# A change to a kernel

A Trainium2 kernel in Tile for eight cores. Each change is traced through the code before it is run; then its result is given, and at the end why.

## The inputs

From the reference program:

~~~python
D_MODEL = 1024
BATCH = 1
SEQ = 512
DEPTH = 2
N_MIXERS = 4
RMS_EPS = 1e-6
LN_EPS = 1e-5
SSD_EXPAND = 2
SSD_D_INNER = SSD_EXPAND * D_MODEL
SSD_HEAD_DIM = 64
SSD_N_HEADS = SSD_D_INNER // SSD_HEAD_DIM
SSD_N_GROUPS = 8
SSD_HEADS_PER_GROUP = SSD_N_HEADS // SSD_N_GROUPS
SSD_D_STATE = 128
SSD_CONV = 4
SSD_CHUNK = 128
SSD_BC_DIM = SSD_N_GROUPS * SSD_D_STATE
SSD_CONV_DIM = SSD_D_INNER + 2 * SSD_BC_DIM
SSD_IN_DIM = SSD_D_INNER + SSD_CONV_DIM + SSD_N_HEADS
CONF_WIDTH = D_MODEL
CONF_KERNEL = 31
LRU_WIDTH = 1280
LRU_BLOCK = 256
LRU_N_BLOCKS = LRU_WIDTH // LRU_BLOCK
LRU_CONV = 4
LRU_C = 8.0
SGU_CHUNK = 128
SGU_FFN = 4 * D_MODEL
SGU_HALF = SGU_FFN // 2
SGU_GROUPS = 8
SGU_GROUP_DIM = SGU_HALF // SGU_GROUPS
FFN_HIDDEN = 2816
FFN_CONV = 3
kernel_name = 'hybrid_interleaved_ssd_conformer_rglru_gmlp'
_first_inputs = setup_float32
_narrow_inputs = setup_float32
~~~

The reference program's inputs, by name, type and shape, before any split over the cores:

~~~text
x: bfloat16 [1, 512, 1024]
norm_mix: bfloat16 [2, 1024]
norm_ffn: bfloat16 [2, 1024]
norm_final: bfloat16 [1024]
a_in_proj: bfloat16 [1, 1024, 6176]
a_conv_w: bfloat16 [1, 4, 4096]
a_conv_b: bfloat16 [1, 4096]
a_dt_bias: bfloat16 [1, 32]
a_log: bfloat16 [1, 32]
a_d_skip: bfloat16 [1, 32]
a_norm: bfloat16 [1, 2048]
a_out_proj: bfloat16 [1, 2048, 1024]
b_pw1_w: bfloat16 [1, 1024, 2048]
b_pw1_b: bfloat16 [1, 2048]
b_dw_w: bfloat16 [1, 31, 1024]
b_dw_b: bfloat16 [1, 1024]
b_ln_g: bfloat16 [1, 1024]
b_ln_b: bfloat16 [1, 1024]
b_pw2_w: bfloat16 [1, 1024, 1024]
b_pw2_b: bfloat16 [1, 1024]
c_in_w: bfloat16 [0, 1024, 2560]
c_in_b: bfloat16 [0, 2560]
c_conv_w: bfloat16 [0, 4, 1280]
c_conv_b: bfloat16 [0, 1280]
c_ga_w: bfloat16 [0, 5, 256, 256]
c_ga_b: bfloat16 [0, 5, 256]
c_gx_w: bfloat16 [0, 5, 256, 256]
c_gx_b: bfloat16 [0, 5, 256]
c_lambda: bfloat16 [0, 1280]
c_out_w: bfloat16 [0, 1280, 1024]
c_out_b: bfloat16 [0, 1024]
d_in_w: bfloat16 [0, 1024, 4096]
d_in_b: bfloat16 [0, 4096]
d_ln_g: bfloat16 [0, 2048]
d_ln_b: bfloat16 [0, 2048]
d_sp_w: bfloat16 [0, 8, 128, 128]
d_sp_b: bfloat16 [0, 8, 128]
d_out_w: bfloat16 [0, 2048, 1024]
d_out_b: bfloat16 [0, 1024]
f_up_w: bfloat16 [2, 1024, 5632]
f_conv_w: bfloat16 [2, 3, 5632]
f_conv_b: bfloat16 [2, 5632]
f_down_w: bfloat16 [2, 2816, 1024]
~~~

## The kernel

This version passes the check below. Parts that the changes do not touch are left out, as marked.

~~~python
from concourse import mybir
import concourse.bass as bass
A = mybir.AluOpType
F = mybir.ActivationFunctionType
MESH = ("core_a", "core_b", "hbm")
def input_shard_spec():
    return {
        "a_out_proj": (None, MESH, None),
        "f_down_w": (None, MESH, None),
        "a_dt_bias": (None, MESH),
        "a_log": (None, MESH),
        "a_d_skip": (None, MESH),
        "a_norm": (None, MESH),
        "b_dw_w": (None, None, MESH),
        "b_dw_b": (None, MESH),
    }
def kernel(tc, ins, outs):
    nc = tc.nc
    bf, f32 = mybir.dt.bfloat16, mybir.dt.float32
    V, S, G, T = nc.vector, nc.scalar, nc.gpsimd, nc.tensor
    ds = bass.ds
    out = outs[0]
    GRP = [list(range(8))]
    W = 256
    x = ins["x"][0]
    pid = nc.partition_id()
    with tc.sbuf_pool(name="wp", bufs=1) as wp, tc.sbuf_pool(name="tp", bufs=2) as tp, \
            tc.psum_pool(name="pm", bufs=7) as pm, tc.psum_pool(name="pk", bufs=1) as pk, tc.manual_schedule():
        def wt(name, shape, dt=bf, tag=None):
            return wp.tile(shape, dt, name=name, tag=tag or name)
        def mm_ps():
            return pm.tile([128, 512], f32, name="mm")
        def sm_ps():
            return pm.tile([128, 512], f32, name="mm")
        def tr_ps():
            return pm.tile([128, 1024], bf, name="mm")
        def bc(ap, shape):
            return ap.to_broadcast(shape)
        xall = wt("xall", [128, 4, 1024], tag="shA")
        xt = [xall[:, i, :] for i in range(4)]
        xo = wt("xo", [64, 1024])
        nm_nat = wt("nm_nat", [10, 128])
        gbc = wt("gbc", [128, 1024])
        cv_nat = wt("cv_nat", [5, 512])
        p_nat = wt("p_nat", [82, 128])
        f_nat = wt("f_nat", [16, 352])
        al = wt("al", [128, 4])
        dtb = wt("dtb", [128, 4])
# ... lines 49 to 55 left out
        w_up = [[wt(f"w_up0{v}", [128, 8, 352]) for v in range(2)], None]
        w_dn = [wt("w_dn0", [128, 3, 1024]), None]
        w_p2 = wt("w_p2", [128, 8, 1024])
        ident = wt("ident", [128, 128])
# ... lines 60 to 63 left out
        U = wt("U", [128, 128])
        mneg = wt("mneg", [128, 128])
        mhalf = wt("mhalf", [128, 4], f32)
        V.memset(ones[:], 1.0)
        G.affine_select(out=ident[:], in_=ones[:, 0:128], pattern=[[-1, 128]], compare_op=A.is_equal,
                        fill=0.0, base=0, channel_multiplier=1)
        V.memset(onesf[:], 1.0)
        V.memset(mhalf[:], -0.5)
        G.affine_select(out=U[:], in_=ones[:, 0:128], pattern=[[1, 128]], compare_op=A.is_ge,
                        fill=0.0, base=0, channel_multiplier=-1)
        V.memset(oinv[:], 1.0 / 1024.0)
        Q = nc.sync
        ip = ins["a_in_proj"][0]
        cw, cb_ = ins["a_conv_w"][0], ins["a_conv_b"]
        def wload(q, dst, src, c0, n):
            return q.dma_start(out=dst, in_=src[:, ds(c0, n)].rearrange("(t p) c -> p t c", p=128))
        for i in range(4):
            Q.dma_start(out=xt[i], in_=x[128 * i:128 * i + 128, :])
        S.dma_start(out=gbc[:], in_=ins["norm_mix"][0].partition_broadcast(128))
        G.dma_start(out=dtb[:], in_=ins["a_dt_bias"][0].partition_broadcast(128))
        G.dma_start(out=al[:], in_=ins["a_log"][0].partition_broadcast(128))
        G.dma_start(out=cv_nat[0:4, 256:384], in_=cw[:, ds(pid * 128 + 2048, 128)])
        G.dma_start(out=cv_nat[0:4, 384:512], in_=cw[:, ds(pid * 128 + 3072, 128)])
        G.dma_start(out=cv_nat[0:4, 0:256], in_=cw[:, ds(pid * 256, 256)])
# ... lines 88 to 90 left out
        Q.dma_start(out=cv_nat[4:5, 0:256], in_=cb_[:, ds(pid * 256, 256)])
        Q.dma_start(out=cv_nat[4:5, 256:384], in_=cb_[:, ds(pid * 128 + 2048, 128)])
        Q.dma_start(out=cv_nat[4:5, 384:512], in_=cb_[:, ds(pid * 128 + 3072, 128)])
        wload(Q, w_x[:], ip, pid * 256 + 2048, 256)
        wload(Q, w_z[:], ip, pid * 256, 256)
        Q.dma_start(out=dk[:], in_=ins["a_d_skip"][0].partition_broadcast(128))
        Q.dma_start(out=nm_nat[0:8, :], in_=ins["norm_mix"][1].rearrange("(t p) -> t p", p=128))
        Q.dma_start(out=nm_nat[8:10, :], in_=ins["a_norm"][0].rearrange("(r p) -> r p", p=128))
        Q.dma_start(out=w_o[:], in_=ins["a_out_proj"][0].rearrange("(t p) c -> p t c", p=128))
        for b in range(2):
            Q.dma_start(out=xo[32 * b:32 * b + 32, :], in_=x[ds(pid * 32 + 256 * b, 32), :])
        def fcol(l, v, k):
            return 6 * v + 3 * l + k if k < 3 else 12 + 2 * v + l
        def ffn_loads(l):
            fu, fd = ins["f_up_w"][l], ins["f_down_w"][l]
            for v in range(2):
                wload(Q, w_up[l][v][:], fu, pid * 352 + 2816 * v, 352)
            Q.dma_start(out=w_dn[l][:, 0:2, :], in_=fd[0:256, :].rearrange("(t p) c -> p t c", p=128))
            Q.dma_start(out=w_dn[l][0:96, 2, :], in_=fd[256:352, :])
# ... lines 110 to 114 left out
        Q.dma_start(out=p_nat[0:16, :], in_=ins["norm_ffn"].rearrange("l (t p) -> (l t) p", p=128))
        Q.dma_start(out=p_nat[16:24, :], in_=ins["norm_final"].rearrange("(t p) -> t p", p=128))
        Q.dma_start(out=p_nat[24:32, :], in_=ins["b_pw2_b"][0].rearrange("(t p) -> t p", p=128))
        Q.dma_start(out=p_nat[32:40, :], in_=ins["b_ln_g"][0].rearrange("(t p) -> t p", p=128))
        Q.dma_start(out=p_nat[40:48, :], in_=ins["b_ln_b"][0].rearrange("(t p) -> t p", p=128))
        Q.dma_start(out=p_nat[48:50, :], in_=ins["b_pw1_b"][0].rearrange("(v c) -> v c", v=2)[:, ds(pid * 128, 128)])
        Q.dma_start(out=p_nat[50:81, :], in_=ins["b_dw_w"][0])
        Q.dma_start(out=p_nat[81:82, :], in_=ins["b_dw_b"][:, :])
        Q.dma_start(out=w_p2[:], in_=ins["b_pw2_w"][0].rearrange("(t p) c -> p t c", p=128))
        NE = 9
        ex = {}
        for b in range(2):
            ex["ys", b] = wt(f"r_ys{b}", [128, 8, 9, 32])
            ex["u1", b] = wt(f"r_u1{b}", [128, 8, 256])
            ex["f1", b] = wt(f"r_f1{b}", [128, 8, 256])
            ex["u2", b] = wt(f"r_u2{b}", [128, 8, 256])
            ex["cf", b] = wt(f"r_cf{b}", [128, 8, 32])
        bufs = list(ex.values())
        for b in range(2):
            ex["u3", b] = ex["u1", b]
            ex["f2", b] = ex["f1", b]
            ex["o", b] = ex["u2", b]
        keys = list(ex)
        with tc.collective(replica_groups=GRP, shared_outs=[t_[:] for t_ in bufs], sems=len(keys)) as cc:
            sem = {k: cc.sems[i] for i, k in enumerate(keys)}
            def ag(key, src):
                n = cc.remote_dma_broadcast_einops(ex[key][:], src, remote_sem=sem[key], repeat="R p f -> S p R f")
                cc.wait_inc(sem[key], n, acquire=[ex[key][:]])
            def a2a(key, src):
                o = ex[key][:]
                if len(o.shape) == 4:
                    o = o.rearrange("p r a b -> p r (a b)")
                    src = src.rearrange("p s a b -> p s (a b)")
                n = cc.remote_dma_broadcast_einops(o, src, remote_sem=sem[key], rearrange="R p S f -> S p R f")
                cc.wait_inc(sem[key], n, acquire=[ex[key][:]])
            keep = pk.tile([128, 512], f32, name="keep")
            def warm(n):
                for _ in range(n):
                    T.matmul(keep[:], lhsT=ident[:], rhs=ones[:], start=True, stop=True)
            def run(main, *sides, every=1):
                sides = list(sides)
                for i, _ in enumerate(main):
                    if i % every == every - 1:
                        for sd_ in sides:
                            next(sd_, None)
                for sd_ in sides:
                    for _ in sd_:
                        pass
            def chain(*gens):
                for g_ in gens:
                    yield from g_
            def sums(p, lhs):
                for i, l_ in enumerate(lhs):
                    T.matmul(p[0:32, 0:1], lhsT=l_, rhs=ones[:, 0:1], start=(i == 0), stop=(i == len(lhs) - 1))
            def rstd_diag(p, scale, eps):
                v = tp.tile([32, 1], f32, name="rv")
                V.tensor_scalar(v[:], p[0:32, 0:1], scale, eps, A.mult, A.add)
                r = tp.tile([32, 1], f32, name="rr")
                G.tensor_tensor(r[:], v[:], mhalf[0:32, 0:1], A.pow)
                d_ = tp.tile([32, 32], f32, name="rd")
                V.tensor_scalar(d_[:], identf[:], r[:], None, A.mult)
                return d_
            def spread(p, d_):
                T.matmul(p[:, 32:64], lhsT=onesf[:], rhs=d_[:], start=True, stop=True)
                return p[:, 32:64]
            def k8(t_):
                return t_.rearrange("p (k e) -> p k e", k=8)
            def norm_steps(b, gcol, finish):
                sq = tp.tile([128, 8, 32], bf, name="nsq")
                S.activation(sq[:], h[b][:], F.Square)
                hg = tp.tile([128, 8, 32], f32, name="hg")
                G.tensor_tensor(hg[:], h[b][:], bc(gcol.unsqueeze(2), [128, 8, 32]), A.mult)
                yield
                p = sm_ps()
                sums(p, [sq[:, k, :] for k in range(8)])
                d_ = rstd_diag(p, 1.0 / 1024.0, 1e-6)
                yield
                r = spread(p, d_)
                u = tp.tile([128, 8, 32], bf, name="nu")
                V.tensor_tensor(u[:], hg[:], bc(r.unsqueeze(1), [128, 8, 32]), A.mult)
                finish(u)
                yield
            def send_u(key):
                def f(u):
                    ag(key, u[:].rearrange("p k e -> p (k e)"))
                return f
            def reduce8(key, n):
                p = sm_ps()
                rc = ex[key]
                for r in range(8):
                    src = rc[:, r].rearrange("p a e -> p (a e)")[:, 0:n] if len(rc.shape) == 4 else rc[:, r, :]
                    T.matmul(p[:, 0:n], lhsT=ident[:], rhs=src, start=(r == 0), stop=(r == 7))
                return p
            def uview(key):
                return ex[key][:].rearrange("p r (k e) -> p r k e", k=8)
            def resid_steps(key, b, gcol, finish):
                p = reduce8((key, b), 256)
                V.tensor_tensor(h[b][:], k8(p[:, 0:256]), h[b][:], A.add)
                yield from norm_steps(b, gcol, finish)
            def ssd_resid_steps(b):
                p = reduce8(("ys", b), 256)
                q = sm_ps()
                sums(q, [ex["ys", b][:, i, 8, :] for i in range(8)])
                yt = tp.tile([128, 8, 32], f32, name="yt")
                S.activation(yt[:], k8(p[:, 0:256]), F.Copy)
                d_ = rstd_diag(q, 1.0 / 2048.0, 1e-6)
                yield
                r = spread(q, d_)
                yt2 = tp.tile([128, 8, 32], f32, name="yt2")
                V.tensor_tensor(yt2[:], yt[:], bc(r.unsqueeze(1), [128, 8, 32]), A.mult)
                V.tensor_tensor(h[b][:], h[b][:], yt2[:], A.add)
                yield from norm_steps(b, g_ffn[0], send_u(("u1", b)))
            S.preload_act_table_set("natural_log_exp_and_others")
            u0all = wt("u0all", [128, 2, 8, 256], tag="shC")
            u0 = [u0all[:, b] for b in range(2)]
            ss0 = [wt(f"ss0{b}", [128, 2], f32) for b in range(2)]
# ... lines 231 to 237 left out
            def rstd0(b):
                v0 = tp.tile([128, 2], f32, name="v0")
                V.tensor_scalar(v0[:], ss0[b][:], 1.0 / 1024.0, 1e-6, A.mult, A.add)
                G.tensor_tensor(r0[b][:], v0[:], mhalf[:, 0:2], A.pow)
            def scale_g(i):
                V.tensor_tensor(xt[i], xt[i], gbc[:], A.mult)
# ... lines 244 to 274 left out
            def in_pair(b, i0):
                p = mm_ps()
                for e in range(2):
                    for k in range(8):
                        T.matmul(p[:, W * e:W * e + W], lhsT=wsel[i0 + e](k), rhs=u0[b][:, k, :], start=(k == 0), stop=(k == 7))
                V.tensor_copy(rawt[:, i0:i0 + 2, 3 + W * b:3 + W * b + W], p[:].rearrange("p (e t) -> p e t", e=2))
# ... lines 281 to 313 left out
            V.scalar_tensor_tensor(dts[:], dv[:], 0.0, dl[:], A.max, A.add)
            dA = wt("dA", [128, 4, 4], f32)
            V.scalar_tensor_tensor(dA[:], dts[:], -1.0, bc(ea[:].unsqueeze(1), [128, 4, 4]), A.mult, A.mult)
            dh = wt("dh", [128, 16])
            V.tensor_copy(dh[:], dA[:].rearrange("p c j -> p (c j)"))
            dlo = wt("dlo", [128, 16])
            V.tensor_tensor(dlo[:], dA[:].rearrange("p c j -> p (c j)"), dh[:], A.subtract)
            in_pair(0, 2)
            nacs = wt("nacs", [128, 16], f32)
            Eall = wt("Eall", [128, 4, 4, 128], tag="shD")
            Ee = [Eall[:, c] for c in range(4)]
            Ll = [wt(f"Ll{c}", [128, 4, 128]) for c in range(4)]
            def decay(c):
                R = mm_ps()
                for j in range(4):
                    q = 4 * c + j
                    T.matmul(R[:, 128 * j:128 * j + 128], lhsT=bc(dh[:, q:q + 1], [128, 128]), rhs=U[:], start=True, stop=False)
                    T.matmul(R[:, 128 * j:128 * j + 128], lhsT=bc(dlo[:, q:q + 1], [128, 128]), rhs=U[:], start=False, stop=True)
                Rv = R[:].rearrange("p (j t) -> p j t", j=4)
                Rm = tp.tile([128, 4, 128], f32, name="Rm")
                for j in range(4):
                    V.scalar_tensor_tensor(Rm[:, j, :], Rv[:, j, :], nacs[:, 4 * c + j:4 * c + j + 1], mneg[:], A.add, A.add)
                if c > 0:
                    S.activation(Ee[c], Rv, F.Exp)
                S.activation(Ll[c][:], Rm[:], F.Exp)
            pac = sm_ps()
            T.matmul(pac[:, 0:16], lhsT=U[:], rhs=dh[:], start=True, stop=False)
            T.matmul(pac[:, 0:16], lhsT=U[:], rhs=dlo[:], start=False, stop=True)
            V.tensor_scalar(nacs[:], pac[:, 0:16], -1.0, None, A.mult)
            decay(0)
            decay(1)
# ... lines 345 to 362 left out
            def z_pair(b):
                p = mm_ps()
                for i in range(2):
                    for k in range(8):
                        T.matmul(p[:, W * i:W * i + W], lhsT=w_z[:, k, 128 * i:128 * i + 128], rhs=u0[b][:, k, :], start=(k == 0), stop=(k == 7))
                S.activation(zs[b][:], p[:].rearrange("p (e t) -> p e t", e=2), F.Silu)
# ... lines 369 to 377 left out
            def core_a(c):
                b, cs = c // 2, slice(128 * (c % 2), 128 * (c % 2) + 128)
                BT, CT = act[2][b][:, cs], act[3][b][:, cs]
                pcb = sm_ps()
                T.matmul(pcb[:, 0:128], lhsT=BT, rhs=CT, start=True, stop=True)
                ptx = tr_ps()
                if c < 3:
                    T.transpose(ptx[:, 256:384], BT, ident[:])
                T.transpose(ptx[:, 0:128], act[0][b][:, cs], ident[:])
                T.transpose(ptx[:, 128:256], act[1][b][:, cs], ident[:])
                cbm = tp.tile([128, 128], bf, name="cbm")
                S.activation(cbm[:], pcb[:, 0:128], F.Copy)
                M = tp.tile([128, 4, 128], bf, name="M")
                V.tensor_tensor(M[:], Ll[c][:], bc(cbm[:].unsqueeze(1), [128, 4, 128]), A.mult)
                xd = tp.tile([128, 4, 64], bf, name="xd")
                V.tensor_tensor(xd[:], ptx[:, 0:256].rearrange("p (j e) -> p j e", j=4),
                                bc(dts[:, c, :].unsqueeze(2), [128, 4, 64]), A.mult)
                CE = Bn = xw = None
                if c < 3:
                    Bn = tp.tile([128, 128], bf, name="Bn")
                    S.activation(Bn[:], ptx[:, 256:384], F.Copy)
                    xw = tp.tile([128, 4, 64], bf, name="xw")
                    V.tensor_tensor(xw[:], xd[:], bc(Ll[c][:, :, 127:128], [128, 4, 64]), A.mult)
                if c > 0:
                    CE = tp.tile([128, 4, 128], bf, name="CE")
                    V.tensor_tensor(CE[:], Ee[c], bc(CT.unsqueeze(1), [128, 4, 128]), A.mult)
                state[c] = (M, xd, CE, Bn, xw)
            def core_s(c):
# ... lines 406 to 409 left out
                Sb = tp.tile([128, 4, 64], bf, name="Sb")
# ... lines 411 to 413 left out
                else:
                    sd_ = tp.tile([128, 4, 64], f32, name="sd")
# ... lines 416 to 420 left out
            def core_y(c, pyv):
                cs = slice(128 * (c % 2), 128 * (c % 2) + 128)
                M, xd, CE, Bn, xw = state[c]
                for j in range(4):
                    o = pyv[64 * (j % 2):64 * (j % 2) + 64, j // 2, cs]
                    T.matmul(o, lhsT=xd[:, j, :], rhs=M[:, j, :], start=True, stop=(c == 0))
                    if c > 0:
                        T.matmul(o, lhsT=state["S", c][:, j, :], rhs=CE[:, j, :], start=False, stop=True)
            def y_out(b, pyv):
                snd = wt(f"s_ys{b}", [128, 8, 9, 32], tag=f"snd{b}")
                yg, sq = [], []
                for i in range(2):
                    yd = tp.tile([128, W], bf, name="yd")
                    V.scalar_tensor_tensor(yd[:], act[i][b][:], Dc[:, i:i + 1], pyv[:, i, :], A.mult, A.add)
                    g_ = tp.tile([128, W], bf, name=f"yg{i}")
                    V.tensor_tensor(g_[:], yd[:], zs[b][:, i, :], A.mult)
                    q_ = tp.tile([128, W], bf, name=f"ysq{i}")
                    S.activation(q_[:], g_[:], F.Square)
                    yg.append(g_)
                    sq.append(q_)
                yield
                G.tensor_tensor(snd[:, :, 8, :], sq[0][:].rearrange("p (s e) -> p s e", s=8),
                                sq[1][:].rearrange("p (s e) -> p s e", s=8), A.add)
                for d2 in range(4):
                    p = mm_ps()
                    for e in range(2):
                        d = 2 * d2 + e
                        for t in range(2):
                            T.matmul(p[:, W * e:W * e + W], lhsT=w_o[:, t, 128 * d:128 * d + 128], rhs=yg[t][:], start=(t == 0), stop=(t == 1))
                    o = snd[:, :, 2 * d2:2 * d2 + 2, :].rearrange("p s d e -> p d s e")
                    i_ = p[:].rearrange("p (d s e) -> p d s e", d=2, s=8)
                    if d2 % 2 == 0:
                        S.activation(o, i_, F.Copy)
                    else:
                        V.tensor_copy(o, i_)
                    if d2 == 3:
                        a2a(("ys", b), snd[:])
                    yield
            core_a(0)
            core_a(1)
            z_pair(0)
            py0 = mm_ps()
# ... lines 463 to 467 left out
            core_s(1)
            yo = y_out(0, pyv0)
            next(yo)
            conv_pair(1, 0)
            for _ in yo:
                pass
            core_a(2)
            core_a(3)
            z_pair(1)
            pc = wt("pc", [128, 82], f32)
            t2 = tr_ps()
            T.transpose(t2[:, 0:82], p_nat[:], ident[0:82, 0:82])
            V.tensor_copy(pc[:], t2[:, 0:82])
            fc = wt("fc", [128, 3, 16], f32)
            t3 = tr_ps()
            for m in range(3):
                mp = 128 if m < 2 else 96
                T.transpose(t3[0:mp, 16 * m:16 * m + 16], f_nat[:, 128 * m:128 * m + mp], ident[0:16, 0:16])
            V.tensor_copy(fc[:, 0:2, :], t3[:, 0:32].rearrange("p (m k) -> p m k", m=2))
# ... lines 487 to 491 left out
            for k in range(8):
                T.transpose(t4[:, 64 * k:64 * k + 64], xo[:, 128 * k:128 * k + 128], ident[0:64, 0:64])
            for b in range(2):
                V.tensor_copy(h[b][:], t4[:, 0:512].rearrange("p (k s) -> p k s", k=8)[:, :, 32 * b:32 * b + 32])
            py1 = mm_ps()
            pyv1 = py1[:].rearrange("p (a t) -> p a t", a=2)
            core_s(2)
            core_y(2, pyv1)
            core_y(3, pyv1)
            fdg = [wt(f"fdgd{l}", [128, 3, 3, 128], tag=f"fdg{l}") for l in range(2)]
            def make_fdg(l):
                for m in range(3):
                    mp = 128 if m < 2 else 96
                    V.tensor_tensor(fdg[l][0:mp, m], bc(ident[0:mp, :].unsqueeze(1), [mp, 3, 128]),
                                    bc(fc[0:mp, m, fcol(l, 0, 0):fcol(l, 0, 0) + 3].unsqueeze(2), [mp, 3, 128]), A.mult)
            run(y_out(1, pyv1), ssd_resid_steps(0))
            make_fdg(0)
            w_p1 = wt("w_p1", [128, 2, 8, 128], tag="shD")
            w_p1a, w_p1g = w_p1[:, 0], w_p1[:, 1]
            p1 = ins["b_pw1_w"][0]
            wload(nc.sync, w_p1a, p1, pid * 128, 128)
            wload(nc.sync, w_p1g, p1, pid * 128 + 1024, 128)
            w_up[1] = [wt(f"w_up1{v}", [128, 8, 352], tag=f"shB{v}") for v in range(2)]
            w_dn[1] = wt("w_dn1", [128, 3, 1024], tag="shA")
            ffn_loads(1)
            frs = {}
            def ffn_steps(l, ukey, fkey, b):
                if b == 0:
                    frs[l] = [wt(f"fr{l}{m}", [128, 2, 2 + 512], tag=f"fr{m}") for m in range(3)]
                    for m in range(3):
                        G.memset(frs[l][m][:, :, 0:2], 0.0)
                fr = frs[l]
                uv = uview((ukey, b))
                res = [None] * 3
                val = [None] * 3
                def col(m, v, k):
                    mp = 128 if m < 2 else 96
                    return fc[0:mp, m, fcol(l, v, k):fcol(l, v, k) + 1]
                def up(m):
                    mp = 128 if m < 2 else 96
                    p = mm_ps()
                    for v in range(2):
                        if v == 1 and m > 0:
                            gate(m - 1)
                        po = p[0:mp, W * v:W * v + W].rearrange("p (r e) -> p r e", r=8)
                        for k in range(8):
                            T.matmul(po, lhsT=w_up[l][v][:, k, 128 * m:128 * m + mp], rhs=uv[:, :, k, :], start=(k == 0), stop=(k == 7))
                        yield
                    S.activation(fr[m][0:mp, :, 2 + W * b:2 + W * b + W], p[0:mp, :].rearrange("p (v t) -> p v t", v=2), F.Copy)
                    rr = fr[m][0:mp, 1, :]
                    a0 = tp.tile([128, W], bf, name="fa0")
                    V.tensor_scalar(a0[0:mp, :], rr[:, 2 + W * b:2 + W * b + W], col(m, 1, 2), col(m, 1, 3), A.mult, A.add)
                    a1 = tp.tile([128, W], bf, name="fa1")
                    V.scalar_tensor_tensor(a1[0:mp, :], rr[:, 1 + W * b:1 + W * b + W], col(m, 1, 1), a0[0:mp, :], A.mult, A.add)
                    a2 = tp.tile([128, W], bf, name="fa2")
                    V.scalar_tensor_tensor(a2[0:mp, :], rr[:, W * b:W * b + W], col(m, 1, 0), a1[0:mp, :], A.mult, A.add)
                    val[m] = a2
                def gate(m):
                    mp = 128 if m < 2 else 96
                    pq = mm_ps()
                    for k in range(3):
                        T.matmul(pq[0:mp, 0:W], lhsT=fdg[l][0:mp, m, k, 0:mp], rhs=fr[m][0:mp, 0, W * b + k:W * b + k + W], start=(k == 0), stop=(k == 2))
                    sg = tp.tile([128, W], bf, name="fsg")
                    S.activation(sg[0:mp, :], pq[0:mp, 0:W], F.Silu, bias=col(m, 0, 3))
                    av = tp.tile([128, W], bf, name=f"fav{m}")
                    V.tensor_tensor(av[0:mp, :], sg[0:mp, :], val[m][0:mp, :], A.mult)
                    res[m] = av
# ... lines 559 to 577 left out
                for d2 in range(4):
# ... lines 579 to 583 left out
                    else:
                        V.tensor_copy(o, i_)
                a2a((fkey, b), snd[:].rearrange("p s d e -> p s (d e)"))
                yield
            dwd = wt("dwd", [128, 31, 128], tag="shC")
            def dwd_steps():
                yield
                make_fdg(1)
                yield
                for k0 in range(0, 31, 4):
                    for k in range(k0, min(k0 + 4, 31)):
                        V.tensor_scalar(dwd[:, k, :], ident[:], pc[:, 50 + k:51 + k], None, A.mult)
                    yield
            def u2_send(b):
                def f(u):
                    send_u(("u2", b))(u)
                    G.tensor_tensor(h[b][:], h[b][:], bc(p2b.unsqueeze(2), [128, 8, 32]), A.add)
                return f
            warm(9)
            run(ffn_steps(0, "u1", "f1", 0), ssd_resid_steps(1), dwd_steps())
            run(ffn_steps(0, "u1", "f1", 1), chain(iter([None] * 2), resid_steps("f1", 0, gn[:, 0:8], u2_send(0))))
            hb = wt("hb", [128, 1], f32)
            V.tensor_scalar(hb[:], pc[:, 49:50], 0.5, None, A.mult)
            gl = wt("gl", [128, 30 + 512])
            G.memset(gl[:, 0:30], 0.0)
            def conf_steps(b):
                uv = uview(("u2", b))
                for v, w_ in ((0, w_p1g), (1, w_p1a)):
                    p = mm_ps()
                    po = p[:, 0:W].rearrange("p (r e) -> p r e", r=8)
                    for k in range(8):
                        T.matmul(po, lhsT=w_[:, k, :], rhs=uv[:, :, k, :], start=(k == 0), stop=(k == 7))
                    if v == 0:
                        th = tp.tile([128, W], bf, name="th")
                        S.activation(th[:], p[:, 0:W], F.Tanh, bias=hb[:], scale=0.5)
                        sg = tp.tile([128, W], bf, name="csg")
                        V.tensor_scalar(sg[:], th[:], 0.5, 0.5, A.mult, A.add)
                    else:
                        V.scalar_tensor_tensor(gl[:, 30 + W * b:30 + W * b + W], p[:, 0:W], pc[:, 48:49], sg[:], A.add, A.mult)
                    yield
                q = mm_ps()
                for k in range(31):
                    T.matmul(q[:, 0:W], lhsT=dwd[:, k, :], rhs=gl[:, W * b + k:W * b + k + W], start=(k == 0), stop=(k == 30))
                    if k % 8 == 7:
                        yield
                cs_ = wt(f"s_cf{b}", [128, 8, 32])
                S.activation(cs_[:].rearrange("p s e -> p (s e)"), q[:, 0:W], F.Identity, bias=pc[:, 81:82])
                a2a(("cf", b), cs_[:])
                yield
            def ln_steps(b):
                rc = ex["cf", b]
                pmn = sm_ps()
                for k in range(8):
                    T.matmul(pmn[:, 0:32], lhsT=oinv[:], rhs=rc[:, k, :], start=(k == 0), stop=(k == 7))
                xc = tp.tile([128, 8, 32], f32, name="xc")
                V.scalar_tensor_tensor(xc[:], bc(pmn[:, 0:32].unsqueeze(1), [128, 8, 32]), -1.0, rc[:], A.mult, A.add)
                sq = tp.tile([128, 8, 32], bf, name="nsq")
                S.activation(sq[:], xc[:], F.Square)
                xg = tp.tile([128, 8, 32], f32, name="hg")
                G.tensor_tensor(xg[:], xc[:], bc(lng.unsqueeze(2), [128, 8, 32]), A.mult)
                yield
                q = sm_ps()
                sums(q, [sq[:, k, :] for k in range(8)])
                d_ = rstd_diag(q, 1.0 / 1024.0, 1e-5)
                yield
                r = spread(q, d_)
                xr = tp.tile([128, 8, 32], f32, name="xr")
                V.tensor_tensor(xr[:], xg[:], bc(r.unsqueeze(1), [128, 8, 32]), A.mult)
                xb = tp.tile([128, 8, 32], f32, name="xb")
                V.tensor_tensor(xb[:], xr[:], bc(lnb.unsqueeze(2), [128, 8, 32]), A.add)
                si = tp.tile([128, 8, 32], bf, name="si")
                S.activation(si[:], xb[:], F.Silu)
                yield
                p = mm_ps()
                for d in range(8):
                    for k in range(8):
                        T.matmul(p[:, 32 * d:32 * d + 32], lhsT=w_p2[:, k, 128 * d:128 * d + 128], rhs=si[:, k, :], start=(k == 0), stop=(k == 7))
                V.tensor_tensor(h[b][:], k8(p[:, 0:256]), h[b][:], A.add)
                yield from norm_steps(b, g_ffn[1], send_u(("u3", b)))
            run(conf_steps(0), chain(iter([None]), resid_steps("f1", 1, gn[:, 0:8], u2_send(1))))
            run(conf_steps(1), chain(iter([None]), ln_steps(0)))
            warm(9)
            run(ffn_steps(1, "u3", "f2", 0), ln_steps(1))
            def out_send(b):
                def f(u):
                    pt_ = tr_ps()
                    for k in range(8):
                        T.transpose(pt_[32 * (k // 2):32 * (k // 2) + 32, 128 * (k % 2):128 * (k % 2) + 128], u[:, k, :], ident[:])
                    so = wt(f"s_o{b}", [128, 256])
                    V.tensor_copy(so[:], pt_[:, 0:256])
                    ag(("o", b), so[:])
                return f
            run(ffn_steps(1, "u3", "f2", 1), chain(iter([None] * 2), resid_steps("f2", 0, g_fin, out_send(0))))
            warm(9)
            for _ in resid_steps("f2", 1, g_fin, out_send(1)):
                pass
        for b in range(2):
            for q in range(4):
# ... lines 682 to 685 left out
~~~

## The check

Each version is built for the chip and then run in the instruction-level simulator with its race detector on. The run must end, and the outputs must be finite and agree with the reference within bounds. A version can fail by a data race, a semaphore race, a deadlock, NaN or inf, wrong values, a read of memory that it has not written, or a refusal by the build. The simulator fills memory that was never written with NaN and refuses most reads of bytes that still belong to an earlier tile. Tile gives a tile its slot at its first write; tiles of one tag take their slots in the order in which the code first writes them, while other ready work may be reordered; a deadlock over slots is found when the kernel is built. The race detector takes semaphore waits and drains, with what follows from them, as order. Queue order serves between TensorE's matmuls and transposes, except in the row-tile case below; on another engine it does not order a compute instruction's write after an earlier compute instruction's read, whatever the distance. It also counts as data races, when nothing orders them, two engines on one PSUM bank and 32-partition quadrant, reads included; two matmuls from different row tiles of one tiling mode into one bank and quadrant; and two Pool instructions in which different Q7 cores both read or both write the same 16 partitions, the cores being counted from each operand's start partition. A wait on an engine's compute instruction covers its earlier compute instructions. Most reads of SBUF or PSUM bytes last written under another tensor's name are refused, padding included.

## Change 1, to the kernel above

~~~diff
--- before.py
+++ after.py
@@ -42,7 +42,7 @@
         nm_nat = wt("nm_nat", [10, 128])
         gbc = wt("gbc", [128, 1024])
         cv_nat = wt("cv_nat", [5, 512])
-        p_nat = wt("p_nat", [82, 128])
+        p_nat = wt("p_nat", [83, 128])
         f_nat = wt("f_nat", [16, 352])
         al = wt("al", [128, 4])
         dtb = wt("dtb", [128, 4])
@@ -67,6 +67,7 @@
         V.memset(ones[:], 1.0)
         G.affine_select(out=ident[:], in_=ones[:, 0:128], pattern=[[-1, 128]], compare_op=A.is_equal,
                         fill=0.0, base=0, channel_multiplier=1)
+        V.memset(p_nat[:], 0.0)
         V.memset(onesf[:], 1.0)
         V.memset(mhalf[:], -0.5)
         G.affine_select(out=U[:], in_=ones[:, 0:128], pattern=[[1, 128]], compare_op=A.is_ge,
@@ -119,12 +120,14 @@
         Q.dma_start(out=p_nat[40:48, :], in_=ins["b_ln_b"][0].rearrange("(t p) -> t p", p=128))
         Q.dma_start(out=p_nat[48:50, :], in_=ins["b_pw1_b"][0].rearrange("(v c) -> v c", v=2)[:, ds(pid * 128, 128)])
         Q.dma_start(out=p_nat[50:81, :], in_=ins["b_dw_w"][0])
-        Q.dma_start(out=p_nat[81:82, :], in_=ins["b_dw_b"][:, :])
+        Q.dma_start(out=p_nat[82:83, :], in_=ins["b_dw_b"][:, :])
         Q.dma_start(out=w_p2[:], in_=ins["b_pw2_w"][0].rearrange("(t p) c -> p t c", p=128))
         NE = 9
         ex = {}
         for b in range(2):
-            ex["ys", b] = wt(f"r_ys{b}", [128, 8, 9, 32])
+            ex["ys", b] = wt(f"r_ys{b}", [128, 8, 256])
+            ex["sq", b] = wt(f"r_sq{b}", [128, 8, 32])
+            ex["r1", b] = wt(f"r_r1{b}", [128, 8, 32], f32)
             ex["u1", b] = wt(f"r_u1{b}", [128, 8, 256])
             ex["f1", b] = wt(f"r_f1{b}", [128, 8, 256])
             ex["u2", b] = wt(f"r_u2{b}", [128, 8, 256])
@@ -134,6 +137,7 @@
             ex["u3", b] = ex["u1", b]
             ex["f2", b] = ex["f1", b]
             ex["o", b] = ex["u2", b]
+            ex["r3", b] = ex["r1", b]
         keys = list(ex)
         with tc.collective(replica_groups=GRP, shared_outs=[t_[:] for t_ in bufs], sems=len(keys)) as cc:
             sem = {k: cc.sems[i] for i, k in enumerate(keys)}
@@ -142,9 +146,6 @@
                 cc.wait_inc(sem[key], n, acquire=[ex[key][:]])
             def a2a(key, src):
                 o = ex[key][:]
-                if len(o.shape) == 4:
-                    o = o.rearrange("p r a b -> p r (a b)")
-                    src = src.rearrange("p s a b -> p s (a b)")
                 n = cc.remote_dma_broadcast_einops(o, src, remote_sem=sem[key], rearrange="R p S f -> S p R f")
                 cc.wait_inc(sem[key], n, acquire=[ex[key][:]])
             keep = pk.tile([128, 512], f32, name="keep")
@@ -198,12 +199,27 @@
                 def f(u):
                     ag(key, u[:].rearrange("p k e -> p (k e)"))
                 return f
+            def norm_late_steps(b, gcol, ukey, rkey):
+                u = tp.tile([128, 8, 32], bf, name="nu")
+                V.tensor_tensor(u[:], h[b][:], bc(gcol.unsqueeze(2), [128, 8, 32]), A.mult)
+                ag((ukey, b), u[:].rearrange("p k e -> p (k e)"))
+                sq = tp.tile([128, 8, 32], bf, name="nsq")
+                S.activation(sq[:], h[b][:], F.Square)
+                yield
+                p = sm_ps()
+                sums(p, [sq[:, k, :] for k in range(8)])
+                d_ = rstd_diag(p, 1.0 / 1024.0, 1e-6)
+                yield
+                r = spread(p, d_)
+                rs = tp.tile([128, 32], f32, name="nrs")
+                V.tensor_copy(rs[:], r)
+                ag((rkey, b), rs[:])
+                yield
             def reduce8(key, n):
                 p = sm_ps()
                 rc = ex[key]
                 for r in range(8):
-                    src = rc[:, r].rearrange("p a e -> p (a e)")[:, 0:n] if len(rc.shape) == 4 else rc[:, r, :]
-                    T.matmul(p[:, 0:n], lhsT=ident[:], rhs=src, start=(r == 0), stop=(r == 7))
+                    T.matmul(p[:, 0:n], lhsT=ident[:], rhs=rc[:, r, :], start=(r == 0), stop=(r == 7))
                 return p
             def uview(key):
                 return ex[key][:].rearrange("p r (k e) -> p r k e", k=8)
@@ -211,19 +227,22 @@
                 p = reduce8((key, b), 256)
                 V.tensor_tensor(h[b][:], k8(p[:, 0:256]), h[b][:], A.add)
                 yield from norm_steps(b, gcol, finish)
+            rsy = {}
+            def ssd_rstd_steps(b):
+                q = sm_ps()
+                sums(q, [ex["sq", b][:, i, :] for i in range(8)])
+                d_ = rstd_diag(q, 1.0 / 2048.0, 1e-6)
+                yield
+                r = spread(q, d_)
+                rsy[b] = tp.tile([128, 32], f32, name="rsy")
+                V.tensor_copy(rsy[b][:], r)
+                yield
             def ssd_resid_steps(b):
                 p = reduce8(("ys", b), 256)
-                q = sm_ps()
-                sums(q, [ex["ys", b][:, i, 8, :] for i in range(8)])
-                yt = tp.tile([128, 8, 32], f32, name="yt")
-                S.activation(yt[:], k8(p[:, 0:256]), F.Copy)
-                d_ = rstd_diag(q, 1.0 / 2048.0, 1e-6)
-                yield
-                r = spread(q, d_)
                 yt2 = tp.tile([128, 8, 32], f32, name="yt2")
-                V.tensor_tensor(yt2[:], yt[:], bc(r.unsqueeze(1), [128, 8, 32]), A.mult)
+                V.tensor_tensor(yt2[:], k8(p[:, 0:256]), bc(rsy[b][:].unsqueeze(1), [128, 8, 32]), A.mult)
                 V.tensor_tensor(h[b][:], h[b][:], yt2[:], A.add)
-                yield from norm_steps(b, g_ffn[0], send_u(("u1", b)))
+                yield from norm_late_steps(b, g_ffn[0], "u1", "r1")
             S.preload_act_table_set("natural_log_exp_and_others")
             u0all = wt("u0all", [128, 2, 8, 256], tag="shC")
             u0 = [u0all[:, b] for b in range(2)]
@@ -316,8 +335,6 @@
             V.scalar_tensor_tensor(dA[:], dts[:], -1.0, bc(ea[:].unsqueeze(1), [128, 4, 4]), A.mult, A.mult)
             dh = wt("dh", [128, 16])
             V.tensor_copy(dh[:], dA[:].rearrange("p c j -> p (c j)"))
-            dlo = wt("dlo", [128, 16])
-            V.tensor_tensor(dlo[:], dA[:].rearrange("p c j -> p (c j)"), dh[:], A.subtract)
             in_pair(0, 2)
             nacs = wt("nacs", [128, 16], f32)
             Eall = wt("Eall", [128, 4, 4, 128], tag="shD")
@@ -327,8 +344,7 @@
                 R = mm_ps()
                 for j in range(4):
                     q = 4 * c + j
-                    T.matmul(R[:, 128 * j:128 * j + 128], lhsT=bc(dh[:, q:q + 1], [128, 128]), rhs=U[:], start=True, stop=False)
-                    T.matmul(R[:, 128 * j:128 * j + 128], lhsT=bc(dlo[:, q:q + 1], [128, 128]), rhs=U[:], start=False, stop=True)
+                    T.matmul(R[:, 128 * j:128 * j + 128], lhsT=bc(dh[:, q:q + 1], [128, 128]), rhs=U[:], start=True, stop=True)
                 Rv = R[:].rearrange("p (j t) -> p j t", j=4)
                 Rm = tp.tile([128, 4, 128], f32, name="Rm")
                 for j in range(4):
@@ -337,8 +353,7 @@
                     S.activation(Ee[c], Rv, F.Exp)
                 S.activation(Ll[c][:], Rm[:], F.Exp)
             pac = sm_ps()
-            T.matmul(pac[:, 0:16], lhsT=U[:], rhs=dh[:], start=True, stop=False)
-            T.matmul(pac[:, 0:16], lhsT=U[:], rhs=dlo[:], start=False, stop=True)
+            T.matmul(pac[:, 0:16], lhsT=U[:], rhs=dh[:], start=True, stop=True)
             V.tensor_scalar(nacs[:], pac[:, 0:16], -1.0, None, A.mult)
             decay(0)
             decay(1)
@@ -427,7 +442,7 @@
                     if c > 0:
                         T.matmul(o, lhsT=state["S", c][:, j, :], rhs=CE[:, j, :], start=False, stop=True)
             def y_out(b, pyv):
-                snd = wt(f"s_ys{b}", [128, 8, 9, 32], tag=f"snd{b}")
+                snd = wt(f"s_ys{b}", [128, 8, 8, 32], tag=f"snd{b}")
                 yg, sq = [], []
                 for i in range(2):
                     yd = tp.tile([128, W], bf, name="yd")
@@ -438,9 +453,10 @@
                     S.activation(q_[:], g_[:], F.Square)
                     yg.append(g_)
                     sq.append(q_)
-                yield
-                G.tensor_tensor(snd[:, :, 8, :], sq[0][:].rearrange("p (s e) -> p s e", s=8),
-                                sq[1][:].rearrange("p (s e) -> p s e", s=8), A.add)
+                sqs = tp.tile([128, W], bf, name="sqs")
+                V.tensor_tensor(sqs[:], sq[0][:], sq[1][:], A.add)
+                a2a(("sq", b), sqs[:].rearrange("p (s e) -> p s e", s=8))
+                yield
                 for d2 in range(4):
                     p = mm_ps()
                     for e in range(2):
@@ -454,7 +470,7 @@
                     else:
                         V.tensor_copy(o, i_)
                     if d2 == 3:
-                        a2a(("ys", b), snd[:])
+                        a2a(("ys", b), snd[:].rearrange("p s d e -> p s (d e)"))
                     yield
             core_a(0)
             core_a(1)
@@ -469,15 +485,17 @@
             yo = y_out(0, pyv0)
             next(yo)
             conv_pair(1, 0)
+            core_a(2)
             for _ in yo:
                 pass
-            core_a(2)
             core_a(3)
+            yr = ssd_rstd_steps(0)
+            next(yr)
             z_pair(1)
-            pc = wt("pc", [128, 82], f32)
+            pc = wt("pc", [128, 83], f32)
             t2 = tr_ps()
-            T.transpose(t2[:, 0:82], p_nat[:], ident[0:82, 0:82])
-            V.tensor_copy(pc[:], t2[:, 0:82])
+            T.transpose(t2[:, 0:83], p_nat[:], ident[0:83, 0:83])
+            V.tensor_copy(pc[:], t2[:, 0:83])
             fc = wt("fc", [128, 3, 16], f32)
             t3 = tr_ps()
             for m in range(3):
@@ -493,10 +511,13 @@
                 T.transpose(t4[:, 64 * k:64 * k + 64], xo[:, 128 * k:128 * k + 128], ident[0:64, 0:64])
             for b in range(2):
                 V.tensor_copy(h[b][:], t4[:, 0:512].rearrange("p (k s) -> p k s", k=8)[:, :, 32 * b:32 * b + 32])
+            next(yr)
             py1 = mm_ps()
             pyv1 = py1[:].rearrange("p (a t) -> p a t", a=2)
             core_s(2)
             core_y(2, pyv1)
+            rs0 = ssd_resid_steps(0)
+            next(rs0)
             core_y(3, pyv1)
             fdg = [wt(f"fdgd{l}", [128, 3, 3, 128], tag=f"fdg{l}") for l in range(2)]
             def make_fdg(l):
@@ -504,8 +525,16 @@
                     mp = 128 if m < 2 else 96
                     V.tensor_tensor(fdg[l][0:mp, m], bc(ident[0:mp, :].unsqueeze(1), [mp, 3, 128]),
                                     bc(fc[0:mp, m, fcol(l, 0, 0):fcol(l, 0, 0) + 3].unsqueeze(2), [mp, 3, 128]), A.mult)
-            run(y_out(1, pyv1), ssd_resid_steps(0))
+            yo = y_out(1, pyv1)
+            next(yo)
+            next(rs0)
+            next(yo)
+            next(yo)
             make_fdg(0)
+            for _ in rs0:
+                pass
+            for _ in yo:
+                pass
             w_p1 = wt("w_p1", [128, 2, 8, 128], tag="shD")
             w_p1a, w_p1g = w_p1[:, 0], w_p1[:, 1]
             p1 = ins["b_pw1_w"][0]
@@ -515,29 +544,27 @@
             w_dn[1] = wt("w_dn1", [128, 3, 1024], tag="shA")
             ffn_loads(1)
             frs = {}
-            def ffn_steps(l, ukey, fkey, b):
+            def ffn_steps(l, ukey, rkey, fkey, b):
                 if b == 0:
                     frs[l] = [wt(f"fr{l}{m}", [128, 2, 2 + 512], tag=f"fr{m}") for m in range(3)]
                     for m in range(3):
                         G.memset(frs[l][m][:, :, 0:2], 0.0)
                 fr = frs[l]
                 uv = uview((ukey, b))
+                rr_ = ex[rkey, b][:]
                 res = [None] * 3
                 val = [None] * 3
                 def col(m, v, k):
                     mp = 128 if m < 2 else 96
                     return fc[0:mp, m, fcol(l, v, k):fcol(l, v, k) + 1]
-                def up(m):
+                def scaled(m, vs, p):
                     mp = 128 if m < 2 else 96
-                    p = mm_ps()
-                    for v in range(2):
-                        if v == 1 and m > 0:
-                            gate(m - 1)
-                        po = p[0:mp, W * v:W * v + W].rearrange("p (r e) -> p r e", r=8)
-                        for k in range(8):
-                            T.matmul(po, lhsT=w_up[l][v][:, k, 128 * m:128 * m + mp], rhs=uv[:, :, k, :], start=(k == 0), stop=(k == 7))
-                        yield
-                    S.activation(fr[m][0:mp, :, 2 + W * b:2 + W * b + W], p[0:mp, :].rearrange("p (v t) -> p v t", v=2), F.Copy)
+                    n = len(vs)
+                    V.tensor_tensor(fr[m][0:mp, vs[0]:vs[0] + n, 2 + W * b:2 + W * b + W].rearrange("p v (r e) -> p v r e", r=8),
+                                    p[0:mp, 0:n * W].rearrange("p (v r e) -> p v r e", v=n, r=8),
+                                    bc(rr_[0:mp].unsqueeze(1), [mp, n, 8, 32]), A.mult)
+                def value(m):
+                    mp = 128 if m < 2 else 96
                     rr = fr[m][0:mp, 1, :]
                     a0 = tp.tile([128, W], bf, name="fa0")
                     V.tensor_scalar(a0[0:mp, :], rr[:, 2 + W * b:2 + W * b + W], col(m, 1, 2), col(m, 1, 3), A.mult, A.add)
@@ -546,6 +573,26 @@
                     a2 = tp.tile([128, W], bf, name="fa2")
                     V.scalar_tensor_tensor(a2[0:mp, :], rr[:, W * b:W * b + W], col(m, 1, 0), a1[0:mp, :], A.mult, A.add)
                     val[m] = a2
+                def up(m):
+                    mp = 128 if m < 2 else 96
+                    p = mm_ps()
+                    for i, v in enumerate((0, 1) if m < 2 else (1, 0)):
+                        if i == 1 and m > 0:
+                            gate(m - 1)
+                        if m == 2 and i == 1:
+                            p = mm_ps()
+                        o = W * v if m < 2 else 0
+                        po = p[0:mp, o:o + W].rearrange("p (r e) -> p r e", r=8)
+                        for k in range(8):
+                            T.matmul(po, lhsT=w_up[l][v][:, k, 128 * m:128 * m + mp], rhs=uv[:, :, k, :], start=(k == 0), stop=(k == 7))
+                        yield
+                        if m == 2:
+                            scaled(m, [v], p)
+                            if v == 1:
+                                value(m)
+                    if m < 2:
+                        scaled(m, [0, 1], p)
+                        value(m)
                 def gate(m):
                     mp = 128 if m < 2 else 96
                     pq = mm_ps()
@@ -585,27 +632,35 @@
                         V.tensor_copy(o, i_)
                 a2a((fkey, b), snd[:].rearrange("p s d e -> p s (d e)"))
                 yield
-            dwd = wt("dwd", [128, 31, 128], tag="shC")
+            dwd = wt("dwd", [128, 4, 8, 32])
+            dwp = wt("dwp", [128, 4, 8])
+            id4 = wt("id4", [128, 32])
+            gx = [wt(f"gx{g}", [128, 30 + 512], tag=f"gx{g}") for g in range(4)]
             def dwd_steps():
                 yield
                 make_fdg(1)
                 yield
-                for k0 in range(0, 31, 4):
-                    for k in range(k0, min(k0 + 4, 31)):
-                        V.tensor_scalar(dwd[:, k, :], ident[:], pc[:, 50 + k:51 + k], None, A.mult)
-                    yield
+                for g in range(4):
+                    G.memset(gx[g][:, 0:30], 0.0)
+                    for sh in range(4):
+                        G.tensor_copy(dwp[32 * sh:32 * sh + 32, g, :], pc[32 * g:32 * g + 32, 50 + sh:50 + sh + 29:4])
+                V.tensor_tensor(id4[:], ident[:, 0:32], ident[:, 32:64], A.add)
+                V.tensor_tensor(id4[:], id4[:], ident[:, 64:96], A.add)
+                V.tensor_tensor(id4[:], id4[:], ident[:, 96:128], A.add)
+                yield
+                V.tensor_tensor(dwd[:].rearrange("p g q c -> p (g q) c"), bc(id4[:].unsqueeze(1), [128, 32, 32]),
+                                bc(dwp[:].rearrange("p g q -> p (g q)").unsqueeze(2), [128, 32, 32]), A.mult)
+                yield
             def u2_send(b):
                 def f(u):
                     send_u(("u2", b))(u)
                     G.tensor_tensor(h[b][:], h[b][:], bc(p2b.unsqueeze(2), [128, 8, 32]), A.add)
                 return f
             warm(9)
-            run(ffn_steps(0, "u1", "f1", 0), ssd_resid_steps(1), dwd_steps())
-            run(ffn_steps(0, "u1", "f1", 1), chain(iter([None] * 2), resid_steps("f1", 0, gn[:, 0:8], u2_send(0))))
+            run(ffn_steps(0, "u1", "r1", "f1", 0), chain(ssd_rstd_steps(1), ssd_resid_steps(1)), dwd_steps())
+            run(ffn_steps(0, "u1", "r1", "f1", 1), chain(iter([None] * 2), resid_steps("f1", 0, gn[:, 0:8], u2_send(0))))
             hb = wt("hb", [128, 1], f32)
             V.tensor_scalar(hb[:], pc[:, 49:50], 0.5, None, A.mult)
-            gl = wt("gl", [128, 30 + 512])
-            G.memset(gl[:, 0:30], 0.0)
             def conf_steps(b):
                 uv = uview(("u2", b))
                 for v, w_ in ((0, w_p1g), (1, w_p1a)):
@@ -619,15 +674,26 @@
                         sg = tp.tile([128, W], bf, name="csg")
                         V.tensor_scalar(sg[:], th[:], 0.5, 0.5, A.mult, A.add)
                     else:
-                        V.scalar_tensor_tensor(gl[:, 30 + W * b:30 + W * b + W], p[:, 0:W], pc[:, 48:49], sg[:], A.add, A.mult)
+                        gl = tp.tile([128, W], bf, name="gl")
+                        V.scalar_tensor_tensor(gl[:], p[:, 0:W], pc[:, 48:49], sg[:], A.add, A.mult)
                     yield
+                n_ = 0
+                for g in range(4):
+                    for sh in range(4):
+                        o = gx[g][32 * sh:32 * sh + 32, 30 + W * b - sh:30 + W * b - sh + W]
+                        if n_ % 3 == 2:
+                            S.activation(o, gl[32 * g:32 * g + 32, :], F.Copy)
+                        else:
+                            V.tensor_copy(o, gl[32 * g:32 * g + 32, :])
+                        n_ += 1
+                yield
                 q = mm_ps()
-                for k in range(31):
-                    T.matmul(q[:, 0:W], lhsT=dwd[:, k, :], rhs=gl[:, W * b + k:W * b + k + W], start=(k == 0), stop=(k == 30))
-                    if k % 8 == 7:
-                        yield
+                for k in range(8):
+                    for g in range(4):
+                        T.matmul(q[32 * g:32 * g + 32, 0:W], lhsT=dwd[:, g, k, :], rhs=gx[g][:, W * b + 4 * k:W * b + 4 * k + W], start=(k == 0), stop=(k == 7))
+                yield
                 cs_ = wt(f"s_cf{b}", [128, 8, 32])
-                S.activation(cs_[:].rearrange("p s e -> p (s e)"), q[:, 0:W], F.Identity, bias=pc[:, 81:82])
+                S.activation(cs_[:].rearrange("p s e -> p (s e)"), q[:, 0:W], F.Identity, bias=pc[:, 82:83])
                 a2a(("cf", b), cs_[:])
                 yield
             def ln_steps(b):
@@ -647,9 +713,9 @@
                 d_ = rstd_diag(q, 1.0 / 1024.0, 1e-5)
                 yield
                 r = spread(q, d_)
-                xr = tp.tile([128, 8, 32], f32, name="xr")
+                xr = tp.tile([128, 8, 32], f32, name="yt2")
                 V.tensor_tensor(xr[:], xg[:], bc(r.unsqueeze(1), [128, 8, 32]), A.mult)
-                xb = tp.tile([128, 8, 32], f32, name="xb")
+                xb = tp.tile([128, 8, 32], f32, name="yt2")
                 V.tensor_tensor(xb[:], xr[:], bc(lnb.unsqueeze(2), [128, 8, 32]), A.add)
                 si = tp.tile([128, 8, 32], bf, name="si")
                 S.activation(si[:], xb[:], F.Silu)
@@ -659,23 +725,37 @@
                     for k in range(8):
                         T.matmul(p[:, 32 * d:32 * d + 32], lhsT=w_p2[:, k, 128 * d:128 * d + 128], rhs=si[:, k, :], start=(k == 0), stop=(k == 7))
                 V.tensor_tensor(h[b][:], k8(p[:, 0:256]), h[b][:], A.add)
-                yield from norm_steps(b, g_ffn[1], send_u(("u3", b)))
+                yield from norm_late_steps(b, g_ffn[1], "u3", "r3")
             run(conf_steps(0), chain(iter([None]), resid_steps("f1", 1, gn[:, 0:8], u2_send(1))))
             run(conf_steps(1), chain(iter([None]), ln_steps(0)))
             warm(9)
-            run(ffn_steps(1, "u3", "f2", 0), ln_steps(1))
-            def out_send(b):
-                def f(u):
-                    pt_ = tr_ps()
-                    for k in range(8):
-                        T.transpose(pt_[32 * (k // 2):32 * (k // 2) + 32, 128 * (k % 2):128 * (k % 2) + 128], u[:, k, :], ident[:])
-                    so = wt(f"s_o{b}", [128, 256])
-                    V.tensor_copy(so[:], pt_[:, 0:256])
-                    ag(("o", b), so[:])
-                return f
-            run(ffn_steps(1, "u3", "f2", 1), chain(iter([None] * 2), resid_steps("f2", 0, g_fin, out_send(0))))
+            run(ffn_steps(1, "u3", "r3", "f2", 0), ln_steps(1))
+            def final_steps(b):
+                p = reduce8(("f2", b), 256)
+                V.tensor_tensor(h[b][:], k8(p[:, 0:256]), h[b][:], A.add)
+                sq = tp.tile([128, 8, 32], bf, name="nsq")
+                S.activation(sq[:], h[b][:], F.Square)
+                u = tp.tile([128, 8, 32], bf, name="nu")
+                V.tensor_tensor(u[:], h[b][:], bc(g_fin.unsqueeze(2), [128, 8, 32]), A.mult)
+                yield
+                q = sm_ps()
+                sums(q, [sq[:, k, :] for k in range(8)])
+                v = tp.tile([128, 1], f32, name="fv")
+                for i in range(4):
+                    V.tensor_scalar(v[32 * i:32 * i + 32, :], q[0:32, 0:1], 1.0 / 1024.0, 1e-6, A.mult, A.add)
+                r = tp.tile([128, 1], f32, name="frs")
+                G.tensor_tensor(r[:], v[:], mhalf[:, 0:1], A.pow)
+                pt_ = tr_ps()
+                for k in range(8):
+                    T.transpose(pt_[32 * (k // 2):32 * (k // 2) + 32, 128 * (k % 2):128 * (k % 2) + 128], u[:, k, :], ident[:])
+                yield
+                so = wt(f"s_o{b}", [128, 256])
+                V.tensor_scalar(so[:], pt_[:, 0:256], r[:], None, A.mult)
+                ag(("o", b), so[:])
+                yield
+            run(ffn_steps(1, "u3", "r3", "f2", 1), chain(iter([None] * 2), final_steps(0)))
             warm(9)
-            for _ in resid_steps("f2", 1, g_fin, out_send(1)):
+            for _ in final_steps(1):
                 pass
         for b in range(2):
             for q in range(4):
~~~

### Trace

1. The diff in order.
- `p_nat`/`pc` grow to 83 rows/columns; a V.memset zeroes `p_nat`; the depthwise bias moves to row 82.
- `r_ys` shrinks to [128,8,256]; `r_sq` and `r_r1` are new; `r3` aliases `r1`; the key list grows by six.
- `a2a` loses its 4-D branch. `norm_late_steps` sends unscaled u, then rstd.
- `reduce8` is simplified. `ssd_rstd_steps` is split out and stores `rsy`.
- `dlo` and its matmuls go.
- `y_out` sends `sqs` separately. `core_a(2)` and the `yr`/`rs0`/`yo` generators are reordered.
- `ffn_steps` takes `rkey` and scales on VectorE; m = 2 uses two PSUM tiles.
- The depthwise convolution becomes packed: `dwd` [128,4,8,32], `dwp`, `id4`, `gx` ×4.
- `xr` and `xb` take the name `yt2`. `final_steps` replaces `out_send`.

2. `p_nat`. Rows 0–80 and 82 come from DMAs; row 81 stays at the memset's 0. The memset stands before the DMAs in the code, so the overlapping writes are a tracked dependency. The transpose covers all 83 rows with `ident[0:83, 0:83]`, giving `pc[:, 81]` = 0 and the bias in `pc[:, 82]`, which the Identity activation now reads. Consistent.

3. Receive buffers and semaphores. `bufs` is taken before the aliases, so it holds each tile once, while `keys` gives `r1` and `r3` separate semaphores. Can a peer's `r3` overwrite `r1` while this core still reads it? `scaled` reads `r1` for layer 0 before this core's `f1` send. A peer sends `r3` only after receiving `f1`, then `u2`, then `cf` from every core. The chain through the received data orders them.

4. `a2a` shapes. `snd` is passed as [128,8,256] against `r_ys`; `sqs` is viewed as [128,8,32] against `r_sq`; `cs_` matches `r_cf`. No 4-D buffer remains. `ag` of `rs` [128,32] f32 into [128,8,32] f32 also matches.

5. Generator order. `ssd_rstd_steps(0)` has two yields, consumed by `next(yr)` twice; the second sets `rsy[0]` before `ssd_resid_steps(0)` is first advanced. `h[0]` is written before that too. For b = 1, `chain` puts rstd first. Nothing reads `rsy` early.

6. `scaled`: one PSUM input and one SBUF input on VectorE, fp32 compute, bf16 output to SBUF; the PSUM rule of the Trainium skill (at most one tensor input from PSUM) is kept. For m < 2, p holds v = 0 and v = 1 at columns 0 and 256. For m = 2, v = 1 goes first into columns 0:256 and `value(2)` reads only `fr[2][:, 1]`; then a new tile takes v = 0. `gate(1)` runs at i = 1, after `value(1)`. The calls in `down` are partly left out, so no claim is made there.

7. `dlo` removal. The decay now comes from bf16 `dh` alone, both in `pac` and in `R`. This costs precision, but both sums use the same rounded values. Whether the bounds allow it cannot be settled from the code; it remains a value risk.

8. Packed convolution weights. `pc[32g.., 50+sh : 50+sh+29 : 4]`: sh = 0 gives 50, 54, …, 78; sh = 3 gives 53, 57, …, 81. That is eight each, tap = 4q + sh, with tap 31 taken from the zero column. `id4` sums the four 32-column blocks of the identity, so partition 32·sh + c has a 1 at column c. `dwd` is therefore correct, and `dwd[96:128, g, 7, :]` is all zero.

9. Pool copies into `dwp`. The sources start at 32g and the destinations at 32·sh. The sixteen copies write disjoint bytes, and each has its cores counted from its own start. `G.memset(gx[g])` is a 128-partition instruction next to a copy starting at partition 32, so core 2 of one and core 0 of the other write partitions 32–47, though in different tensors. Does that count as a race? If partitions alone decide, it would; if the same bytes are required, it does not. This stays a possible data race.

10. `gx` contents against its reads. Writes, for every g:
- `G.memset(gx[g][:, 0:30], 0.0)` fills columns 0–29.
- `o = gx[g][32 * sh:32 * sh + 32, 30 + W * b - sh:30 + W * b - sh + W]`. At b = 0 this is sh = 0: 30–285; sh = 1: 29–284; sh = 2: 28–283; sh = 3: 27–282.

The matmul reads `gx[g][:, W * b + 4 * k:W * b + 4 * k + W]` on all 128 partitions. At b = 0: k = 0 reads 0–255, k = 4 reads 16–271, k = 7 reads 28–283. On partitions 96–127 column 283 is read while the last written column is 282. Does anything else write it first? The only printed writers of `gx` are the memset and this loop. The b = 1 loop writes 283–538 at sh = 3, but `conf_steps(1)` runs after `conf_steps(0)` has been exhausted, so at this matmul column 283 is unwritten.

11. Does the zero weight make it harmless? The product for those rows is tap 31, weight 0. The memory holds the simulator's NaN, and 0·NaN is NaN, which accumulates into `q[:, 255]` of every group. If the slot had an earlier tenant, the read would be refused instead. At b = 1, k = 7 reads 284–539, while sh = 3 ends at 538, so column 539 is unwritten there as well. The old `gl` was 542 wide, and k = 30 read 30–285, all written; the fault is new.

12. Packed matmul placement. Outputs start at 32g with 32 columns, inside one bank, and K is the full 128 rows, so there is one row tile and four column tiles. Each quadrant has its own group, and `start` clears only its own quadrant's bits by the PSUM page of the Trainium skill. Order holds.

13. `final_steps`. `v` is written in four 32-partition pieces from `q[0:32]`, then pow runs on all 128. The eight transposes fill 4 partition blocks × 2 column halves, and the scale by `r` suits rows that are token positions. Fine.

14. Weighing. The unwritten last column of the sh = 3 copy is reached on every schedule, at `conf_steps(0)`, k = 7, for each g. The Pool core overlap of step 9 is earlier but uncertain, and the precision loss of step 7 would come later. The forecast is a read of never-written memory, with NaN spreading through `cf` as its alternative face.

Verdict before the run: it reads memory that it has not written, or goes out of bounds (chance of passing: 4 in 100).

### Result

The version read memory that it had not written, or went out of bounds.

~~~text
concourse.bass_interp.WorkerFailure: Worker process crashed during simulation: 1 (exit code 1), 2 (exit code 1), 3 (exit code 1), 4 (exit code 1), 5 (exit code 1), 6 (exit code 1), 7 (exit code 1), 8 (exit code 1)
Worker 1 raised RuntimeError: Attempt to read data for sbuf tensor gx0_899 (id: 161) accessed memory that's partially uninitialized
(The other workers' errors are in this exception's `raised`, and on stderr.)
~~~

## Trying a fix

Step 10 found it: `gx0_899` is `gx[0]`, whose column 283 on partitions 96–127 is unwritten when `k` = 7 reads it at `b` = 0; column 539 follows at `b` = 1. A repair can give the zero-weight tap finite data; the memset covers both columns in all four tiles.

~~~diff
--- before.py
+++ after.py
@@ -642,5 +642,5 @@
                 yield
                 for g in range(4):
-                    G.memset(gx[g][:, 0:30], 0.0)
+                    G.memset(gx[g][:], 0.0)
                     for sh in range(4):
                         G.tensor_copy(dwp[32 * sh:32 * sh + 32, g, :], pc[32 * g:32 * g + 32, 50 + sh:50 + sh + 29:4])
~~~

Every column a matmul reads now holds zero or data, and the zero weight cancels the padding; the later copies overwrite the memset in tracked order. No tile grows. Faults the crash may have hidden weigh more: the Pool copies into `dwp` start at partitions 32, 64 and 96 beside Pool instructions that start at 0, which may count as a race between Q7 cores, and dropping `dlo` costs precision. Chance of passing: 60 in 100.

The patched version passed the check.

The run confirms the diagnosis: the whole-tile memset removes the refused read, and nothing behind it failed the check; no chip ran the patched version. It is a cure, since the multiplied element is now a written zero. The packed convolution stays whole. What it gives up is a narrow memset: Pool now writes 542 columns per tile instead of 30, and every copy into the tile overlaps it, where before only the copies that reach into columns 0–29 did. The clean run also answers the forecast's worries about Q7 cores and `dlo`, for this check.

## Why change 1 failed

The deciding rule is the stated check: a matmul's read of never-written memory fails, whatever weight the value would meet. Before the change one `gl` row served all taps without a shift, so its zeroed head and its data covered every column read. On a chip the stale bytes would be multiplied by zero, harmless if finite, but Inf or NaN patterns would spoil the last output column of the block. What those bytes hold there is not settled.

The trace in hindsight. The forecast was right, and step 10 decided it. Step 11 is right that the zero weight does not excuse the read, but the NaN that it expected in `q` never formed: the simulator stopped at the read itself, with no earlier tenant needed.

Step 9 left a "possible data race" between the `gx` memset and the `dwp` copies. The two write different tensors, so no bytes are shared, but the check's Pool rule speaks of partitions. The patched version keeps both instructions, with a wider memset, and passes, so the detector does not object to the pair as scheduled. Step 7's precision doubt is settled for this check too: the patched version also lacks `dlo`. Step 6 set aside left-out lines of the FFN's down part, and the verdict did not rest on them.

To carry over. When a convolution is packed into shifted copies of its input, compare for every shift the columns written with the columns that the matmul reads, at both ends and including rows whose weight is zero, since those are read as well; here the largest shift fell one column short at the end.
